# Branch A's intra-chunk tree: diagonal and fine levels kept in a compact 32-column tile, then expanded into `att`

A Trainium2 kernel in raw Bass, reviewed for correctness before it was run.

## The reference

~~~python
import math
import jax, jax.numpy as jnp
from jax import lax
import numpy as np
D_MODEL = 1024
BATCH = 1
SEQ = 512
DEPTH = 1
D_A = 512
HEAD_DIM_A = 128
N_HEADS_A = D_A // HEAD_DIM_A
CHUNK_A = 64
N_HEADS_B = 8
HEAD_DIM_B = 64
D_B = N_HEADS_B * HEAD_DIM_B
IDX_HEADS = 8
IDX_DIM = 64
TOPK_MAX = 256
Q_BLOCK = 128
N_BUCKETS = 32
MAX_DISTANCE = 128
ALPHA = (2 * DEPTH) ** 0.25
BETA = (8 * DEPTH) ** -0.25
LN_EPS = 1e-5
RMS_EPS = 1e-6
SPLITS = [D_A, D_A, D_A, D_A, D_B, D_B, D_B, D_B, IDX_HEADS * IDX_DIM, IDX_DIM, IDX_HEADS, D_MODEL, D_MODEL]
N_IN = sum(SPLITS)
kernel_name = "hgrn2_dsa_gated_hybrid_deepnorm"
def layer_norm(x, g, b):
    xf = x.astype(jnp.float32)
    mu = jnp.mean(xf, axis=-1, keepdims=True)
    var = jnp.mean(jnp.square(xf - mu), axis=-1, keepdims=True)
    return ((xf - mu) * lax.rsqrt(var + LN_EPS) * g.astype(jnp.float32) + b.astype(jnp.float32)).astype(x.dtype)
def t5_bucket(dist):
    max_exact = N_BUCKETS // 2
    d = jnp.maximum(dist, 0)
    df = jnp.maximum(d, 1).astype(jnp.float32)
    large = max_exact + (jnp.log(df / max_exact) / math.log(MAX_DISTANCE / max_exact)
                         * (N_BUCKETS - max_exact)).astype(jnp.int32)
    large = jnp.minimum(large, N_BUCKETS - 1)
    return jnp.where(d < max_exact, d, large)
def hgrn2_mix(q, f_logit, i, lb):
    B, L, _ = q.shape
    nc = L // CHUNK_A
    f32 = jnp.float32
    fl = f_logit.astype(f32)
    lbf = lb.astype(f32)
    log_f = jnp.logaddexp(jnp.log(lbf), jnp.log1p(-lbf) + jax.nn.log_sigmoid(fl))
    k = (1.0 - lbf) * jax.nn.sigmoid(-fl)
    def heads(t):
        return t.astype(f32).reshape(B, nc, CHUNK_A, N_HEADS_A, HEAD_DIM_A).transpose(1, 0, 3, 2, 4)
    qh, kh, vh, gh = heads(q), heads(k), heads(i), heads(log_f)
    bcum = jnp.cumsum(gh, axis=-2)
    causal = jnp.tril(jnp.ones((CHUNK_A, CHUNK_A), dtype=bool))[:, :, None]
    def step(S, inp):
        qc, kc, vc, bc = inp
        o_inter = jnp.einsum('bhtk,bhkv->bhtv', qc * jnp.exp(bc), S)
        diff = bc[:, :, :, None, :] - bc[:, :, None, :, :]
        decay = jnp.where(causal, jnp.exp(jnp.where(causal, diff, 0.0)), 0.0)
        scores = jnp.einsum('bhtk,bhtsk,bhsk->bhts', qc, decay, kc)
        o = o_inter + jnp.einsum('bhts,bhsv->bhtv', scores, vc)
        b_last = bc[:, :, -1:, :]
        S = jnp.exp(b_last[:, :, 0, :, None]) * S + jnp.einsum('bhsk,bhsv->bhkv', kc * jnp.exp(b_last - bc), vc)
        return S, o
    S0 = jnp.zeros((B, N_HEADS_A, HEAD_DIM_A, HEAD_DIM_A), f32)
    _, o = lax.scan(step, S0, (qh, kh, vh, bcum))
    return o.transpose(1, 0, 3, 2, 4).reshape(B, L, N_HEADS_A, HEAD_DIM_A)
def dsa_mix(q, k, v, q_idx, k_idx, w_idx, rel_bias):
    B, L, _ = q.shape
    f32 = jnp.float32
    topk = min(TOPK_MAX, L // 4)
    nb = L // Q_BLOCK
    kh = k.reshape(B, L, N_HEADS_B, HEAD_DIM_B)
    vh = v.reshape(B, L, N_HEADS_B, HEAD_DIM_B)
    kif = k_idx.astype(f32)
    key_pos = jnp.arange(L, dtype=jnp.int32)
    bidx = jnp.arange(B)[:, None, None]
    def to_blocks(t):
        return t.reshape(B, nb, Q_BLOCK, t.shape[-1]).transpose(1, 0, 2, 3)
    def block(args):
        qb, qib, wb, start = args
        qpos = start + jnp.arange(Q_BLOCK, dtype=jnp.int32)
        causal = key_pos[None, :] <= qpos[:, None]
        qi = qib.astype(f32).reshape(B, Q_BLOCK, IDX_HEADS, IDX_DIM)
        dots = jnp.einsum('bthd,bsd->bths', qi, kif) * (IDX_DIM ** -0.5)
        score = jnp.einsum('bth,bths->bts', wb.astype(f32) * (IDX_HEADS ** -0.5), jax.nn.relu(dots))
        score = jnp.where(causal[None], score, -jnp.inf)
        _, idx = lax.top_k(score, topk)
        valid = idx <= qpos[None, :, None]
        ks = kh[bidx, idx]
        vs = vh[bidx, idx]
        qh = qb.reshape(B, Q_BLOCK, N_HEADS_B, HEAD_DIM_B)
        logits = jnp.einsum('bthd,btkhd->bhtk', qh, ks).astype(f32) * (HEAD_DIM_B ** -0.5)
        bias = rel_bias[t5_bucket(qpos[None, :, None] - idx)].astype(f32)
        logits = logits + bias.transpose(0, 3, 1, 2)
        logits = jnp.where(valid[:, None], logits, -jnp.inf)
        p = jax.nn.softmax(logits, axis=-1)
        o = jnp.einsum('bhtk,btkhd->bthd', p.astype(vs.dtype), vs)
        return o.reshape(B, Q_BLOCK, D_B)
    starts = jnp.arange(nb, dtype=jnp.int32) * Q_BLOCK
    o = lax.map(block, (to_blocks(q), to_blocks(q_idx), to_blocks(w_idx), starts))
    return o.transpose(1, 0, 2, 3).reshape(B, L, D_B)
def hybrid_layer(x, w_in, b_in, w_up_a, w_up_b, w_out, lb, norm_a_g, rel_bias, ln_g, ln_b):
    B, L, _ = x.shape
    proj = jnp.einsum('bld,dn->bln', x, w_in) + b_in
    cuts = [int(c) for c in np.cumsum(SPLITS)[:-1]]
    qa, fa, ia, za, qb, kb, vb, zb, qi, ki, wi, ga, gb = jnp.split(proj, cuts, axis=-1)
    oa = hgrn2_mix(qa, fa, ia, lb)
    oa = oa * lax.rsqrt(jnp.mean(jnp.square(oa), axis=-1, keepdims=True) + RMS_EPS)
    oa = oa.reshape(B, L, D_A) * norm_a_g.astype(jnp.float32)
    ua = jnp.einsum('blc,cd->bld', (oa.astype(x.dtype) * jax.nn.silu(za)), w_up_a)
    ob = dsa_mix(qb, kb, vb, qi, ki, wi, rel_bias)
    ub = jnp.einsum('blc,cd->bld', ob * jax.nn.silu(zb), w_up_b)
    merged = jax.nn.sigmoid(ga) * ua + jax.nn.sigmoid(gb) * ub
    y = jnp.einsum('bld,de->ble', merged, w_out)
    return layer_norm(ALPHA * x + y, ln_g, ln_b)
def setup_inputs(seed: int = 0) -> dict:
    key = jax.random.key(seed)
    ks = jax.random.split(key, 12)
    f32 = jnp.float32
    x = jax.random.normal(ks[0], (BATCH, SEQ, D_MODEL), f32)
    w_in = jax.random.normal(ks[1], (DEPTH, D_MODEL, N_IN), f32) * D_MODEL ** -0.5
    b_in = jax.random.normal(ks[2], (DEPTH, N_IN), f32) * 0.02
    w_up_a = jax.random.normal(ks[3], (DEPTH, D_A, D_MODEL), f32) * (D_A ** -0.5) * BETA
    w_up_b = jax.random.normal(ks[4], (DEPTH, D_B, D_MODEL), f32) * (D_B ** -0.5) * BETA
    w_out = jax.random.normal(ks[5], (DEPTH, D_MODEL, D_MODEL), f32) * (D_MODEL ** -0.5) * BETA
    lb_logits = jax.random.normal(ks[6], (DEPTH, D_A), f32) * 0.5
    norm_a_g = 1.0 + 0.02 * jax.random.normal(ks[7], (DEPTH, D_A), f32)
    rel_bias = jax.random.normal(ks[8], (N_BUCKETS, N_HEADS_B), f32) * 0.5
    ln_g = 1.0 + 0.02 * jax.random.normal(ks[9], (DEPTH, D_MODEL), f32)
    ln_b = 0.02 * jax.random.normal(ks[10], (DEPTH, D_MODEL), f32)
    return {"x": x, "w_in": w_in, "b_in": b_in, "w_up_a": w_up_a, "w_up_b": w_up_b, "w_out": w_out,
            "lb_logits": lb_logits, "norm_a_g": norm_a_g, "rel_bias": rel_bias, "ln_g": ln_g, "ln_b": ln_b}
def reference(x, w_in, b_in, w_up_a, w_up_b, w_out, lb_logits, norm_a_g, rel_bias, ln_g, ln_b):
    lbs = jnp.cumsum(jax.nn.softmax(lb_logits.astype(jnp.float32), axis=0), axis=0)
    lbs = lbs - lbs[0:1]
    h = x
    for layer in range(DEPTH):
        h = hybrid_layer(h, w_in[layer], b_in[layer], w_up_a[layer], w_up_b[layer], w_out[layer],
                         lbs[layer], norm_a_g[layer], rel_bias, ln_g[layer], ln_b[layer])
    return h
_drawn_inputs = setup_inputs
def setup_inputs(seed=0):
    import zlib
    import numpy as np
    out = dict(_drawn_inputs(seed))
    spreads = {}
    factors = {'b_in': 8.0,
     'w_up_b': 2.876,
     'norm_a_g': 8.0,
     'rel_bias': 8.0,
     'ln_g': 2.845,
     'ln_b': 2.92}
    for name, (base, spread) in spreads.items():
        noise = np.random.default_rng([zlib.crc32(name.encode()), seed]).standard_normal(out[name].shape)
        drawn = base * np.exp(spread * noise) if base else spread * noise
        out[name] = __import__('jax').numpy.asarray(drawn.astype(out[name].dtype))
    for name, factor in factors.items():
        out[name] = (out[name] * factor).astype(out[name].dtype)
    return out
~~~

## The kernel before

This version passed the check below.

Parts that the change does not touch are left out, as marked.

~~~python
from contextlib import ExitStack
import numpy as np
import concourse.bass as bass
from concourse import mybir
F32 = mybir.dt.float32
F32R = mybir.dt.float32r
I32 = mybir.dt.int32
ALU = mybir.AluOpType
ACT = mybir.ActivationFunctionType
P = 128
D_MODEL, SEQ, DEPTH = 1024, 512, 1
D_A = D_B = 512
HEADS_A, HEADS_B, HEADS_I = 4, 8, 8
TOPK = min(256, SEQ // 4)
BUCKETS, MAX_DISTANCE = 32, 128
ALPHA = (2 * DEPTH) ** 0.25
LN_EPS, RMS_EPS = 1e-5, 1e-6
KT = D_MODEL // P
TB = SEQ // P
UW = 256
QSCALE = 64 ** -0.5
WSCALE = HEADS_I ** -0.5
NEG = -1e30
TAKEN = -3e38
F_FLOOR = -40.0
SEG = 64
NSEG = SEQ // SEG
LEVELS = (64, 32, 16, 8, 4, 2, 1)
UNITS = ["kiwi", "qi0", "qi1", "zb0", "zb1", "za0", "za1", "qb0", "kb0", "vb0", "qb1", "kb1", "vb1",
         "ia0", "ia1", "fa0", "fa1", "qa0", "qa1", "ga0", "ga1", "ga2", "ga3",
         "gb0", "gb1", "up0", "gb2", "up1", "gb3", "up2", "up3"]
NMAIN = len(UNITS)
NOUT = 4
NU = NMAIN + NOUT
COLUMNS = {"qa": 0, "fa": 512, "ia": 1024, "za": 1536, "qb": 2048, "kb": 2560, "vb": 3072, "zb": 3584,
           "qi": 4096, "ki": 4608, "wi": 4672, "ga": 4680, "gb": 5704}
WKI = 64 + HEADS_I
NPROJ = [sum(n != "kiwi" and not n.startswith("up") for n in UNITS[:u]) for u in range(NMAIN + 1)]
DOTS = [(b, h) for b in range(1, TB) for h in range(HEADS_I)]
ITEMS = [(b, 4 * g + h) for g in range(2) for b in range(TB) for h in range(4)]
GROUPS = [(g, b) for g in range(2) for b in range(TB)]
QK0 = len(DOTS)
TREE0 = QK0 + len(ITEMS)
N_CONSTS = 6
T5W = 3 * P
TREE = [("diag", 0), ("diag", 1), ("lv", 0), ("lv", 1), ("lv", 2), ("128", 0),
        ("lv", 3), ("256", 0), ("lv", 4), ("256", 1), ("lv", 5), ("lv", 6)]
NTREE = len(TREE)
Q_DOTS = 4 * 3
Q_ITEM = [39 + 2 * (i // 2) if i < 16 else 55 + 4 * ((i - 16) // 2) // 3 for i in range(len(ITEMS))]
Q_GROUP = [Q_ITEM[4 * n + 3] + 4 for n in range(len(GROUPS))]
Q_PREP = (64, 68)
Q_NEAR = (72, 78)
Q_TREE = (73, 82)
TREE_AT = (0, 0, 1, 1, 2, 3, 3, 4, 4, 5, 5, 6)
Q_MERGE = Q_TREE[1] + 10
LO_DVE = (0, 1) + tuple(range(Q_PREP[0] // 4 + 1, Q_MERGE // 4 + 2))
ROUNDS = TOPK // 8
DMA_SCRATCH, CONST_BYTES, ALIGNED = 4096, 128, 6144
FAR_COPIES = [sum(b >= 2 and h % 4 < 2 for b, h in ITEMS[:i + 1]) for i in range(len(ITEMS))]
def topk_rounds():
    plan = {}
    for b, first, per in ((1, 18, 1.8), (2, 27, 1.8), (3, 36, 1.8)):
        for r in range(ROUNDS):
            plan.setdefault(first + int(r / per), []).append((b, r))
    return plan
def hybrid_kernel(nc, x_t, x_tok, w_units, w_kiwi, b_cols, b_ia, b_vb, lb_cols, g_cols, rel_bias,
                  ln_g, ln_b, one_hot, ident, causal, tree_masks, out):
    with ExitStack() as ctx:
        def sb(name, shape, dt=F32, stack=ctx):
            return stack.enter_context(nc.sbuf_tensor(name, shape, dt))
        def sem(name):
            return ctx.enter_context(nc.semaphore(name))
# ... lines 74 to 129 left out
            x_raw = sb("x_raw", [P, KT, SEQ], stack=s)
        with ExitStack() as s:
            ln_gb = sb("ln_gb", [P, 2, D_MODEL], stack=s)
            x_res = sb("x_res", [P, TB, D_MODEL], stack=s)
        sb("over_2", [P, 6 * 1024])
        k_c = sb("k_c", [P, 2, 2 * SEQ])
        id_sb = sb("id_sb", [P, P])
        causal_sb = sb("causal_sb", [P, P])
        ones_sb = sb("ones_sb", [P, P])
        masks_sb = sb("masks_sb", [P, len(LEVELS) - 2, 64], I32)
        bias = sb("bias", [P, 2 * NMAIN])
        bias_q = sb("bias_q", [P, 2 * NMAIN])
        bias_ia, bias_vb = sb("bias_ia", [P, D_A]), sb("bias_vb", [P, D_B])
        w_idx = sb("w_idx", [P, TB, HEADS_I])
        lb = sb("lb", [P, 7, HEADS_A])
        g_a = sb("g_a", [P, HEADS_A])
        eps = sb("eps", [P, 2])
        best8 = sb("best8", [P, 8])
        nmax = sb("nmax", [P, 4])
        prob_sum, prob_rcp = sb("prob_sum", [P, 4]), sb("prob_rcp", [P, 4])
        stats, aggr, rstd = sb("stats", [P, TB, 2, 6]), sb("aggr", [P, TB, 2]), sb("rstd", [P, TB, 2])
        ps = [ctx.enter_context(nc.psum_tensor(f"bank{i}", [P, 512], F32)) for i in range(8)]
# ... lines 152 to 155 left out
        t5_row = nc.dram_tensor("t5_row", [HEADS_B, T5W], F32).ap()
# ... lines 157 to 177 left out
        out_out = [sem(f"out_out{j}") for j in range(2)]
        up_out = [sem(f"up_out{j}") for j in range(4)]
        w_idx_done, relu_used, pen_done = sem("w_idx_done"), sem("relu_used"), sem("pen_done")
        logit_pre, exp_done, rcp_done, norm_done = (sem(n) for n in ("logit_pre", "exp_done", "rcp_done", "norm_done"))
        z_sig, gate_a_done = sem("z_sig"), sem("gate_a_done")
        f_dve, f_act, cum_done, k_done = (sem(n) for n in ("forget_dve", "forget_act", "cum_done", "k_done"))
        seg_decay, rl_done, near_done = sem("seg_decay"), sem("rl_done"), sem("near_done")
        reset_set, far_done = sem("reset_set"), sem("far_done")
        dist_end, dist_done = sem("dist_end"), sem("dist_done")
        fac_done, qk_done = sem("fac_done"), sem("qk_done")
        sq_done, rms_done, branch_a = (sem(n) for n in ("sq_done", "rms_done", "branch_a"))
        o_hi_done, o_lo_done = sem("o_hi_done"), sem("o_lo_done")
        mix_done, m_hi_done, m_lo_done = (sem(n) for n in ("mix_done", "m_hi_done", "m_lo_done"))
        y_full, y_aggr = sem("y_full"), sem("y_aggr")
        ln_log, ln_rstd, y_done = sem("ln_log"), sem("ln_rstd"), sem("y_done")
        rounds = topk_rounds()
        def unit_width(u):
            return WKI if u < NMAIN and UNITS[u] == "kiwi" else UW
        def raw(u):
# ... lines 197 to 204 left out
        def wait_split_target(eng, u):
            gb3, up2, up3 = (UNITS.index(n) for n in ("gb3", "up2", "up3"))
            last = {NMAIN: gb3, NMAIN + 1: gb3, NMAIN + 2: up2, NMAIN + 3: up3}.get(u, u - 2)
            if last >= 1:
                eng.wait_ge(part_done, parts(last, 1))
        def parts(u, i):
            return 2 * u + i if u else 1
        def wait_lo(eng, u, n):
            if u in LO_DVE:
                eng.wait_ge(lo_dve, 4 * LO_DVE.index(u) + n)
            else:
                eng.wait_ge(lo_done, 4 * (u - sum(d < u for d in LO_DVE)) + n)
        def wait_proj_out(eng, name, i):
            eng.wait_ge(proj_out[i], NPROJ[UNITS.index(name)] + 1)
        def wait_log_out(eng, idx):
            eng.wait_ge(log_out[idx % 2], idx // 2 + 1)
        def wait_turn_out(eng, idx):
            eng.wait_ge(turn_out[idx % 2], idx // 2 + 1)
        def wait_tree_out(eng, p):
            wait_log_out(eng, TREE0 + NTREE * (p + 1) - 2)
            wait_log_out(eng, TREE0 + NTREE * (p + 1) - 1)
        def wait_lvl_multiplied(eng, p, lv):
            eng.wait_ge(log_full, TREE0 + NTREE * p + TREE.index(("lv", lv)) + 1)
        def items_at(q):
            return [i for i in range(len(ITEMS)) if Q_ITEM[i] == q]
        def groups_at(q):
            return [n for n in range(len(GROUPS)) if Q_GROUP[n] == q]
        def rows(h):
            return slice(64 * (h % 2), 64 * (h % 2) + 64)
        def queries(b):
            return slice(b * P, b * P + P)
        def tree_at(q):
            return [(p, n) for p in range(2) for n in range(NTREE) if Q_TREE[p] + TREE_AT[n] == q]
        def flat(ap):
            return ap.rearrange("p a t -> p (a t)")
        def groups(tile, h):
            return tile.rearrange("p (n w) -> p n w", w=2 * h)
        def strided(base, dims):
            return bass.AP(base.tensor, base.offset, [list(base.ap[0])] + dims)
        def forget_tiles(p):
            return (dec_1, log_1) if p else (dec, k_c)
        def att_blocks(a, h=None):
            step = SEQ + P
            if h is None:
                return strided(att[:, a, 0, 0:P], [[step, TB], [1, P]])
            return strided(att[:, a, 0, h:P], [[step, TB], [2 * h, 64 // h], [1, h]])
        def z_part(n):
            return (z_b if n < 4 else z_a)[:, n % 4, :]
        def wait_dist(eng, p, lv):
            eng.wait_ge(dist_done, 6 * p + lv)
        def part_out_at(q):
            u, i = (q // 4 - 1, 1) if q % 4 == 0 else (q // 4, 0)
            if u < 0 or q % 2 or not UNITS[u][2:].isdigit():
                return None
            return UNITS[u][:2], 2 * int(UNITS[u][2]) + i
# ... lines 260 to 269 left out
        def _(sp):
# ... lines 271 to 279 left out
            for u in range(2, NU):
# ... lines 281 to 287 left out
                if u == 5:
                    sp.wait_ge(row_out, 16)
                    slid = bass.AP(t5_row.tensor, t5_row.offset, [[1, P], [T5W, HEADS_B], [1, 2 * P]])
                    sp.dma_start(t5_turned[:], slid).then_inc(t5_in, 16)
            sp.wait_ge(recur_done, HEADS_A)
            sp.dma_start(ln_gb[:, 0, :], ln_g.partition_broadcast(P)).then_inc(ln_in, 16)
            sp.dma_start(ln_gb[:, 1, :], ln_b.partition_broadcast(P)).then_inc(ln_in, 16)
# ... lines 295 to 304 left out
        def _(pe):
            def split_product(dst, a_hi, a_lo, b_hi, b_lo, first, last):
                nc.tensor.matmul(dst, a_hi, b_hi, start=first, stop=False)
                nc.tensor.matmul(dst, a_hi, b_lo, start=False, stop=False)
# ... lines 309 to 365 left out
            def turn_wi():
                pe.wait_ge(wi_done, 1)
                pe.wait_ge(early_in, 32)
                for t in range(TB):
                    mm = nc.tensor.transpose(turn_bank[0][:, t * HEADS_I:(t + 1) * HEADS_I], wi_t[:, queries(t)],
                                             id_sb[64:WKI, 64:WKI])
                mm.then_inc(wi_turned, 1)
            def quarter_up(u, i, j):
                fill = 2 * (2 * int(UNITS[u][2]) + i) + j
                if fill < 2:
                    wait_log_out(pe, TREE0 + 2 * NTREE - 2 + fill)
                    pe.wait_ge(o_hi_done, 2 * (j + 1))
                    pe.wait_ge(o_lo_done, 2 * (j + 1))
                elif fill < 4:
                    wait_turn_out(pe, len(ITEMS) + HEADS_A - 4 + fill)
                else:
                    pe.wait_ge(up_out[fill % 4], fill // 4)
# ... lines 383 to 388 left out
                if j == 1:
                    mm.then_inc(part_done, 1)
            def log_slot(idx):
                if idx >= 2:
                    wait_log_out(pe, idx - 2)
                return log_bank[idx % 2]
            def dots(i):
# ... lines 396 to 404 left out
                nc.tensor.matmul(dst[:, 0:n], q_hl[:, h, queries(b)], k_lo2[:, 0:n],
                                 start=False, stop=True).then_inc(log_full, 1)
            def scores(i):
                b, h = ITEMS[i]
# ... lines 409 to 413 left out
                nc.tensor.matmul(dst[:, 0:n], q_b[rows(h), h // 2, queries(b)], k_b[rows(h), h // 2, 0:n],
                                 start=True, stop=True).then_inc(log_full, 1)
            def turn_probs(i):
                b, h = ITEMS[i]
# ... lines 418 to 420 left out
                for c in range(b + 1):
                    mm = nc.tensor.transpose(turn_bank[i % 2][:, queries(c)], prob[:, i % 4, queries(c)], id_sb[:])
                mm.then_inc(turn_full, 1)
            def attend(i):
                b, h = ITEMS[i]
# ... lines 426 to 433 left out
                for c in range(b + 1):
                    for e in range(2):
# ... lines 436 to 438 left out
                                              skip_group_check=True)
                        if c == b:
                            mm.then_inc(pv_done, 1)
            def tree(p, n):
                kind, m = TREE[n]
                idx = TREE0 + NTREE * p + n
                dst = log_slot(idx)
                if kind == "diag":
                    pe.wait_ge(k_done, 2 * (p + 1))
                    wait_proj_out(pe, f"qa{p}", m)
                    for t in range(TB):
                        mm = nc.tensor.matmul(dst[:, queries(t)], k_a[:, 2 * p + m, queries(t)],
                                              q_a[:, 2 * p + m, queries(t)], start=True, stop=True)
                elif kind == "lv":
                    if m == 0:
                        pe.wait_ge(near_done, 2 * p + 2)
                    else:
                        pe.wait_ge(qk_done, 2 * (6 * p + m))
                    for a in range(2):
                        for t in range(TB):
                            c = (a * TB + t) * 64
                            if m == 0:
                                parts = ((k_l[:, a, t * P:t * P + 64], q_r[:, a, t * P + 64:t * P + P], 0, 0),)
                            else:
                                key = k_c[:, (m - 1) % 2, a * SEQ + t * P:a * SEQ + t * P + P]
                                query = q_c[:, (m - 1) % 2, a, t * 64:t * 64 + 64]
                                parts = ((key, query, 0, 0),)
                                if m == 1:
                                    parts = ((key[:, 0:32], query[:, 0:32], 0, 0),
                                             (key[:, 64:96], query[:, 32:64], 64, 32))
                            for keys, later, row, col in parts:
                                mm = nc.tensor.matmul(dst[row:row + keys.shape[-1], c + col:c + col + later.shape[-1]],
                                                      keys, later, start=True, stop=True)
                elif kind == "128":
                    pe.wait_ge(far_done, 6 * p + 4)
                    for a in range(2):
                        for t in range(2):
                            mm = nc.tensor.matmul(dst[:, queries(2 * a + t)], far[:, 0, a, queries(t)],
                                                  far[:, 1, a, queries(t)], start=True, stop=True)
                else:
                    pe.wait_ge(far_done, 6 * p + 6)
                    for t in range(2):
                        mm = nc.tensor.matmul(dst[:, t * 256:t * 256 + 256], far[:, 2, m, queries(t)],
                                              far[:, 3, m, :], start=True, stop=True)
                mm.then_inc(log_full, 1)
            def recur(h):
                bank = out_bank[h % 2]
                pe.wait_ge(out_out[h % 2], len(GROUPS) // 2 + h // 2)
                wait_tree_out(pe, h // 2)
                if h == 0:
                    wait_proj_out(pe, "ia1", 0)
                    wait_proj_out(pe, "ia1", 1)
                for s in range(TB):
                    mm = nc.tensor.matmul(bank[:, s * P:SEQ], v_a[:, s, queries(h)], att[:, h % 2, s, s * P:SEQ],
                                          start=(s == 0), stop=(s == TB - 1), skip_group_check=True)
                mm.then_inc(recur_done, 1)
            def mean_square(h):
                i = len(ITEMS) + h
                pe.wait_ge(sq_done, h + 1)
                wait_turn_out(pe, i - 2)
                nc.tensor.matmul(turn_bank[i % 2][:], ones_sb[:], square[:, h % 2, :], start=True,
                                 stop=True).then_inc(turn_full, 1)
            def side(q):
                if q == 8:
# ... lines 503 to 519 left out
            def t5_table():
                pe.wait_ge(table_in, 32)
                pe.wait_ge(w_idx_done, 1)
                nc.tensor.matmul(turn_bank[0][0:HEADS_B, 0:T5W], rel_sb[:], hot_sb[:], start=True,
                                 stop=True).then_inc(table_full, 1)
            opening()
            for u, name in list(enumerate(UNITS))[2:]:
# ... lines 527 to 538 left out
            for half in range(2):
                wait_lo(pe, NMAIN + 2 * half + 1, 4)
                for t in range(TB):
                    bank = y_bank[half][t]
                    if half == 0 and t < 2:
                        pe.wait_ge(out_out[t], len(GROUPS) // 2 + 2)
                    elif half == 0:
                        pe.wait_ge(proj_out[t - 2], NPROJ[NMAIN])
                    else:
                        pe.wait_ge(up_out[t], 2 * KT // 4)
                    for k in range(KT):
# ... lines 550 to 554 left out
                        else:
                            mm = split_product(bank[:].rearrange("p (s n) -> p s n", s=2), *m,
                                               w_hi[:, :, k, :], w_lo[:, :, k, :], k == 0, k == KT - 1)
                    mm.then_inc(y_full, 1)
        @block.scalar
        def _(act):
# ... lines 561 to 574 left out
            def leave_bank(u, i):
# ... lines 576 to 614 left out
                else:
# ... lines 616 to 618 left out
                    elif tile >= 4:
                        act.wait_ge(mix_done, tile - 3)
                nc.scalar.activation(dst, proj_bank[i][:], func, bias=b_col, scale=scale).then_inc(proj_out[i], 1)
            def relu(i):
                b, h = DOTS[i]
# ... lines 624 to 627 left out
                nc.scalar.activation(relus[:, i % 2, 0:n], log_bank[i % 2][:, 0:n], ACT.Relu,
                                     scale=QSCALE).then_inc(log_out[i % 2], 1)
            def softmax_exp(i):
                b, h = ITEMS[i]
# ... lines 632 to 643 left out
            def forget(p, n):
# ... lines 645 to 663 left out
                else:
                    for a in range(2):
                        nc.scalar.activation(k_a[:, 2 * p + a, :], log_sig[:, 1, a * SEQ:a * SEQ + SEQ], ACT.Exp,
                                             bias=lb[:, 6, 2 * p + a:2 * p + a + 1]).then_inc(k_done, 1)
            def near_factors(p):
                act.wait_ge(cum_done, 2 * (p + 1))
                cp = cum[:, 2 * p:2 * p + 2, :]
                if p:
# ... lines 672 to 677 left out
                for dst, src in ((far_f[:, 0, :, 0:4:2], ends[:, :, 1:8:4]), (far_f[:, 1, :, 1:4:2], ends[:, :, 2:8:4]),
                                 (far_f[:, 2, :, 2:3], ends[:, :, 3:4]), (far_f[:, 3, :, 1:2], ends[:, :, 4:5])):
                    nc.scalar.activation(dst, src, ACT.Exp).then_inc(seg_decay, 1)
                nc.scalar.activation(q_r[:], cp, ACT.Exp).then_inc(rl_done, 1)
                act.wait_ge(dist_end, p + 1)
# ... lines 683 to 687 left out
                nc.scalar.activation(v[:, :, h:2 * h], v[:, :, h:2 * h], ACT.Exp).then_inc(fac_done, 1)
                nc.scalar.activation(v[:, :, 0:h], v[:, :, 0:h], ACT.Exp, scale=-1.0).then_inc(fac_done, 1)
            def tree_copy(p, n):
                kind, m = TREE[n]
                if kind == "diag" or (kind == "lv" and m >= 2):
                    return
                idx = TREE0 + NTREE * p + n
                act.wait_ge(log_full, idx + 1)
                bank = log_bank[idx % 2]
                if kind == "lv":
                    for d in range(2):
                        wait_log_out(act, TREE0 + NTREE * p + d)
                    h = LEVELS[m]
                    for row, col in ((0, 0),) if m == 0 else ((0, 0), (64, 32)):
                        keys = slice(row, row + h)
                        src = bank[keys, :].rearrange("p (a t n) -> p a t n", a=2, t=TB)[:, :, :, col:col + h]
                        base = att[keys, 0, 0, row + h:row + 2 * h]
                        ins = nc.scalar.activation(strided(base, [[TB * SEQ, 2], [SEQ + P, TB], [1, h]]), src, ACT.Copy)
                elif kind == "128":
                    for a in range(2):
                        ins = nc.scalar.activation(
                            strided(att[:, a, 0, P:2 * P], [[2 * (SEQ + P), 2], [1, P]]),
                            bank[:, 2 * a * P:2 * a * P + 2 * P].rearrange("p (t n) -> p t n", t=2), ACT.Copy)
                else:
                    ins = nc.scalar.activation(att[:, m, 0:2, 2 * P:SEQ],
                                               bank[:].rearrange("p (t n) -> p t n", t=2), ACT.Copy)
                ins.then_inc(log_out[idx % 2], 1)
            def squares(h):
                act.wait_ge(recur_done, h + 1)
                if h >= 2:
                    act.wait_ge(branch_a, h - 1)
                nc.scalar.activation(square[:, h % 2, :], out_bank[h % 2][:], ACT.Square).then_inc(sq_done, 1)
            def inverse_rms(h):
                i = len(ITEMS) + h
                act.wait_ge(turn_full, i + 1)
                nc.scalar.activation(square[:, h % 2, :], turn_bank[i % 2][:], ACT.Ln,
                                     bias=eps[:, 0:1]).then_inc(turn_out[i % 2], 1)
# ... lines 725 to 727 left out
            def round_merged(m):
                act.wait_ge(mix_done, m + 1)
                nc.scalar.activation(m_hi[:, m, :], mix[:, m % 2, :], ACT.Copy).then_inc(m_hi_done, 1)
            def side(q):
                for i in range(2 * (q - Q_DOTS), 2 * (q - Q_DOTS) + 2):
# ... lines 733 to 746 left out
                    if at == 2:
                        forget(p, 4)
                    if q == Q_NEAR[p] - 1:
                        near_factors(p)
                for p in range(2):
                    for lv in range(max(1, q - Q_TREE[p] + 2), min(6, q - Q_TREE[p] + 2) + 1):
                        level_factors(p, lv)
                for p, n in tree_at(q):
                    tree_copy(p, n)
                for h in range(HEADS_A):
                    if q == Q_TREE[h // 2] + 8:
                        squares(h)
                    if q == Q_TREE[h // 2] + 9:
                        inverse_rms(h)
            nc.scalar.preload_act_table_set("sigmoid_and_others")
            act.dma_start(kiwi_raw[:].rearrange("p k n -> p (k n)"), w_kiwi).then_inc(kiwi_in, 16)
            act.dma_start(bias[:], b_cols).then_inc(early_in, 16)
            act.dma_start(id_sb[:], ident).then_inc(early_in, 16)
            split_hi(0, 0)
            round_x(0)
# ... lines 767 to 779 left out
            for dst, src in ((lb[:, 0, :], lb_cols), (g_a[:], g_cols), (causal_sb[:], causal), (masks_sb[:], tree_masks),
                             (bias_ia[:], b_ia.partition_broadcast(P)), (bias_vb[:], b_vb.partition_broadcast(P))):
                act.dma_start(dst, src).then_inc(consts_in, 16)
            act.wait_ge(pool_set, 1)
            act.wait_ge(early_in, 32)
            for q in range(4 * NMAIN):
# ... lines 786 to 803 left out
                if Q_MERGE <= q < Q_MERGE + 4:
# ... lines 805 to 807 left out
                    nc.scalar.activation(flat(o_hi[:, 2 * j:2 * j + 2, :]), flat(z[:, 2 * j % 4:2 * j % 4 + 2, :]),
                                         ACT.Copy).then_inc(o_hi_done, 1)
                if Q_MERGE + 4 <= q < Q_MERGE + 8:
                    j = q - Q_MERGE - 4
# ... lines 812 to 829 left out
        def _(dve):
# ... lines 831 to 954 left out
            def forget(p, n):
# ... lines 956 to 972 left out
                else:
# ... lines 974 to 977 left out
                    for a in range(2):
                        nc.vector.tensor_tensor_scan(cum[:, 2 * p + a, :], reset[:], log_sig[:, a * SEQ:a * SEQ + SEQ],
                                                     0.0, ALU.mult, ALU.add).then_inc(cum_done, 1)
            def near_products(p):
                dve.wait_ge(rl_done, 2 * p + 2)
                dve.wait_ge(k_done, 2 * (p + 1))
                wait_proj_out(dve, f"qa{p}", 0)
                wait_proj_out(dve, f"qa{p}", 1)
                nc.vector.tensor_tensor(q_r[:], q_r[:], q_a[:, 2 * p:2 * p + 2, :], ALU.mult).then_inc(near_done, 1)
                nc.vector.tensor_tensor(k_l[:], k_l[:], k_a[:, 2 * p:2 * p + 2, :], ALU.mult).then_inc(near_done, 1)
            def far_factors(p):
                dve.wait_ge(seg_decay, 5 * (p + 1))
# ... lines 990 to 994 left out
            def far_products_128(p):
                dve.wait_ge(near_done, 2 * p + 2)
                if p:
                    dve.wait_ge(log_full, TREE0 + NTREE)
                for kind, (src, quad0) in enumerate(((k_l, 0), (q_r, 2))):
                    for a in range(2):
                        s4 = src[:, a, :].rearrange("p (b s t) -> p b s t", b=2, t=SEG)[:, :, quad0:quad0 + 2, :]
                        f4 = far_f[:, kind, a, :].rearrange("p (b s) -> p b s", b=2)
                        nc.vector.tensor_tensor(far[:, kind, a, :].rearrange("p (b s t) -> p b s t", b=2, t=SEG), s4,
                                                f4.unsqueeze(3).broadcast_to([P, 2, 2, SEG]),
                                                ALU.mult).then_inc(far_done, 1)
            def far_products_256(p):
                for kind, (src, half) in enumerate(((k_l, 0), (q_r, 256)), 2):
                    s4 = src[:, :, half:half + 256].rearrange("p a (s t) -> p a s t", t=SEG)
                    nc.vector.tensor_tensor(far[:, kind, :, :].rearrange("p a (s t) -> p a s t", t=SEG), s4,
                                            far_f[:, kind, :, :].unsqueeze(3).broadcast_to([P, 2, 4, SEG]),
                                            ALU.mult).then_inc(far_done, 1)
            def end_distance(p):
                if p:
                    dve.wait_ge(far_done, 6)
                    wait_lvl_multiplied(dve, 0, 0)
                c = flat(cum[:, 2 * p:2 * p + 2, :]).rearrange("p (s t) -> p s t", t=SEG)
                dve.wait_ge(cum_done, 2 * (p + 1))
                nc.vector.tensor_tensor(flat(k_l[:]).rearrange("p (s t) -> p s t", t=SEG),
                                        c[:, :, SEG - 1:SEG].broadcast_to([P, 2 * NSEG, SEG]), c,
# ... lines 1020 to 1024 left out
            def level_products(p, lv):
# ... lines 1026 to 1035 left out
                nc.vector.tensor_tensor(flat(q_c[:, ring]).rearrange("p (n t) -> p n t", t=h), v[:, :, h:2 * h],
                                        q[:, :, h:2 * h], ALU.mult).then_inc(qk_done, 1)
                nc.vector.tensor_tensor(groups(k_c[:, ring, :], h)[:, :, 0:h], v[:, :, 0:h], k[:, :, 0:h],
                                        ALU.mult).then_inc(qk_done, 1)
            def tree_place(p, n):
                kind, m = TREE[n]
                if kind in ("128", "256") or (kind == "lv" and m < 2):
                    return
                idx = TREE0 + NTREE * p + n
                bank = log_bank[idx % 2]
                dve.wait_ge(log_full, idx + 1)
                if kind == "diag":
                    if p:
                        dve.wait_ge(recur_done, m + 1)
                    else:
                        dve.wait_ge(k_done, 4)
                    nc.vector.tensor_tensor(att_blocks(m), bank[:].rearrange("p (t n) -> p t n", t=TB),
                                            id_sb[:].unsqueeze(1).broadcast_to([P, TB, P]),
                                            ALU.mult).then_inc(log_out[idx % 2], 1)
                    return
                h = LEVELS[m]
                link_level(p, m)
                for a in range(2):
                    src = strided(bank[:, a * 256:a * 256 + 256], [[64, TB], [h, 64 // h], [1, h]])
                    mask = strided(masks_sb[:, m - 2, :], [[0, TB], [h, 64 // h], [1, h]])
                    ins = nc.vector.copy_predicated(att_blocks(a, h), mask, src)
                ins.then_inc(log_out[idx % 2], 1)
            def link_level(p, lv):
                wait_log_out(dve, TREE0 + NTREE * p + TREE.index(("lv", lv - 1)))
            def gate_branch_a(h):
                dve.wait_ge(rms_done, h + 1)
                for name in ("za0", "za1"):
                    wait_proj_out(dve, name, 0)
                    wait_proj_out(dve, name, 1)
                root = square[:, h % 2, :]
                nc.vector.tensor_tensor(root, out_bank[h % 2][:], root, ALU.mult).then_inc(out_out[h % 2], 1)
                dve.wait_ge(out_out[h % 2], len(GROUPS) // 2 + h // 2 + 1)
                nc.vector.scalar_tensor_tensor(out=z_a[:, h, :], in0=root, scalar=g_a[:, h:h + 1], in1=z_a[:, h, :],
                                               op0=ALU.mult, op1=ALU.mult).then_inc(branch_a, 1)
            def split_lo(u, j):
                dve.wait_ge(hi_done, 2 * u + j // 2 + 1)
# ... lines 1077 to 1087 left out
            def merge(m):
                u = UNITS.index(f"up{m // 2}")
                dve.wait_ge(part_done, parts(u, m % 2))
                dve.wait_ge(gate_a_done, m // 2 + 1)
                wait_proj_out(dve, f"gb{m // 2}", m % 2)
# ... lines 1093 to 1096 left out
                mx, gb = mix[:, m % 2, :], g_b[:, m % 4, :]
                nc.vector.tensor_tensor(mx, up_bank[fa][:], gate_a[:, m, :], ALU.mult).then_inc(up_out[fa], 1)
                nc.vector.tensor_tensor(gb, up_bank[fb][:], gb, ALU.mult).then_inc(up_out[fb], 1)
                dve.wait_ge(up_out[fa], m // 2 + 1)
                dve.wait_ge(up_out[fb], m // 2 + 1)
# ... lines 1102 to 1189 left out
            dve.wait_ge(early_in, 32)
            nc.vector.tensor_scalar(bias_q[:], bias[:], QSCALE, None, ALU.mult).then_inc(bias_q_done, 1)
            for q in range(4 * NMAIN):
                side(q)
# ... lines 1194 to 1205 left out
            for t in range(TB):
# ... lines 1207 to 1211 left out
                for c in (slice(0, 512), slice(512, 1024)):
# ... lines 1213 to 1215 left out
                    nc.vector.scalar_tensor_tensor(out=y, in0=y, scalar=rstd[:, t, 1:2], in1=ln_gb[:, 1, c],
                                                   op0=ALU.mult, op1=ALU.add).then_inc(y_done, 1)
        @block.gpsimd
        def _(pool):
            nc.gpsimd.memset(ones_sb[:], 1.0 / P)
            nc.gpsimd.memset(eps[:, 0:1], RMS_EPS)
            nc.gpsimd.memset(eps[:, 1:2], LN_EPS).then_inc(pool_set, 1)
            def split_lo(u, j):
                pool.wait_ge(hi_done, 2 * u + j // 2 + 1)
                k = slice(2 * j, 2 * j + 2)
                nc.gpsimd.tensor_tensor(split_target(u, kiwi_lo, x_lo, w_lo)[:, k, :], raw(u)[:, k, :],
                                        split_target(u, kiwi_hi, x_hi, w_hi)[:, k, :].bitcast(F32),
                                        ALU.subtract).then_inc(lo_done, 1)
            def bias_and_penalty(i):
                b, h = ITEMS[i]
                if i == 0:
                    pool.wait_ge(consts_in, 16 * N_CONSTS)
                if h % 4 == 0:
                    pool.wait_ge(t5_done, h // 4 + 1)
                if h == 0 and b:
                    pool.wait_ge(pen_done, b)
                if i >= 2:
                    wait_log_out(pool, QK0 + i - 2)
                n = (b + 1) * P
                if b >= 2 and h % 4 < 2:
                    nc.gpsimd.tensor_copy(logit[:, i % 2, 0:n - 2 * P], pen[b][:, 0:n - 2 * P]).then_inc(logit_far, 1)
                band = min(n, 2 * P)
                nc.gpsimd.tensor_tensor(logit[:, i % 2, n - band:n], t5[:, h, 2 * P - band:],
                                        pen[b][:, n - band:] if b else causal_sb[:], ALU.add).then_inc(logit_pre, 1)
            def make_reset():
                pool.wait_ge(pen_done, TB - 1)
                nc.gpsimd.memset(far_f[:], 1.0).then_inc(reset_set, 1)
                nc.gpsimd.memset(reset[:], 1.0).then_inc(reset_set, 1)
                pool.wait_ge(reset_set, 2)
                nc.gpsimd.memset(reset[:, 0:SEQ:SEG], 0.0).then_inc(reset_set, 1)
            def side(q):
                j = q % 4
                u = q // 4 + 1
                if u >= 2 and u not in LO_DVE:
                    for piece in ((0,), (1, 2), (3,), ())[j]:
                        split_lo(u, piece)
                if q == Q_ITEM[0] - 1:
                    bias_and_penalty(0)
                    bias_and_penalty(1)
                for i in items_at(q):
                    if i + 2 < len(ITEMS):
                        bias_and_penalty(i + 2)
                if q == Q_PREP[0] - 1:
                    make_reset()
            for q in range(4 * NMAIN):
                side(q)
            for u in range(NMAIN + 1, NU):
                for j in range(4):
                    split_lo(u, j)
def t5_one_hot():
    d = np.arange(T5W) - (P - 1)
    exact = BUCKETS // 2
    large = exact + (np.log(np.maximum(d, 1).astype(np.float32) / np.float32(exact))
                     / np.float32(np.log(MAX_DISTANCE / exact)) * (BUCKETS - exact)).astype(np.int32)
    bucket = np.where(d < exact, np.maximum(d, 0), np.minimum(large, BUCKETS - 1))
    hot = np.zeros((BUCKETS, T5W), np.float32)
    hot[bucket, np.arange(T5W)] += 1.0
    hot[BUCKETS - 1] -= 1.0
    return hot
def tree_level_masks():
    key, n = np.arange(P)[:, None], np.arange(64)[None, :]
    return np.stack([(key // (2 * h) == n // h) & (key % (2 * h) < h) for h in LEVELS[2:]], 1).astype(np.int32)
def kernel(**inputs):
    import concourse.bacc as bacc
    from concourse.bass_utils import run_bass_kernel_spmd
    a = {k: np.asarray(v) for k, v in inputs.items()}
    x, w_in, b_in = a["x"][0], a["w_in"][0], a["b_in"][0]
    def unit(rows_by_tile):
        return rows_by_tile.reshape(KT, P, -1).transpose(1, 0, 2).reshape(P, -1)
    units, b_cols = [], np.zeros((P, 2 * NMAIN), np.float32)
    for u, name in enumerate(UNITS):
# ... lines 1292 to 1317 left out
    args = [nc.dram_tensor(f"in_{k}", v.shape, mybir.dt.from_np(v.dtype), kind="ExternalInput").ap()
            for k, v in arrays.items()]
    out = nc.dram_tensor("out_0", (TB, P, D_MODEL), F32, kind="ExternalOutput").ap()
# ... lines 1321 to 1324 left out
~~~

## The change

The diagonal and the five finest levels (16 down to 1) only touch 32x32 blocks on the diagonal. They are therefore multiplied block by block and gathered in a compact tile, `att_d`, with one `copy_predicated` per level covering both heads. GpSimd clears `att_d` and the diagonal blocks of `att` once. ScalarE then copies the four finished 32-row groups into `att` with `expand`. This merges the two diagonal steps into one, shrinks the VectorE work and the masks, and takes VectorE off `att` entirely.

~~~diff
--- before.py
+++ after.py
@@ -42,18 +42,18 @@
 QK0 = len(DOTS)
 TREE0 = QK0 + len(ITEMS)
 N_CONSTS = 6
 T5W = 3 * P
-TREE = [("diag", 0), ("diag", 1), ("lv", 0), ("lv", 1), ("lv", 2), ("128", 0),
+TREE = [("diag", 0), ("lv", 0), ("lv", 1), ("lv", 2), ("128", 0),
         ("lv", 3), ("256", 0), ("lv", 4), ("256", 1), ("lv", 5), ("lv", 6)]
 NTREE = len(TREE)
 Q_DOTS = 4 * 3
 Q_ITEM = [39 + 2 * (i // 2) if i < 16 else 55 + 4 * ((i - 16) // 2) // 3 for i in range(len(ITEMS))]
 Q_GROUP = [Q_ITEM[4 * n + 3] + 4 for n in range(len(GROUPS))]
 Q_PREP = (64, 68)
 Q_NEAR = (72, 78)
 Q_TREE = (73, 82)
-TREE_AT = (0, 0, 1, 1, 2, 3, 3, 4, 4, 5, 5, 6)
+TREE_AT = (0, 1, 1, 2, 3, 3, 4, 4, 5, 5, 6)
 Q_MERGE = Q_TREE[1] + 10
 LO_DVE = (0, 1) + tuple(range(Q_PREP[0] // 4 + 1, Q_MERGE // 4 + 2))
 ROUNDS = TOPK // 8
 DMA_SCRATCH, CONST_BYTES, ALIGNED = 4096, 128, 6144
@@ -135,9 +135,10 @@
         k_c = sb("k_c", [P, 2, 2 * SEQ])
         id_sb = sb("id_sb", [P, P])
         causal_sb = sb("causal_sb", [P, P])
         ones_sb = sb("ones_sb", [P, P])
-        masks_sb = sb("masks_sb", [P, len(LEVELS) - 2, 64], I32)
+        masks_sb = sb("masks_sb", [P, (len(LEVELS) - 2) * 16 + 32], I32)
+        att_d = sb("att_d", [P, 2, TB, 32])
         bias = sb("bias", [P, 2 * NMAIN])
         bias_q = sb("bias_q", [P, 2 * NMAIN])
         bias_ia, bias_vb = sb("bias_ia", [P, D_A]), sb("bias_vb", [P, D_B])
         w_idx = sb("w_idx", [P, TB, HEADS_I])
@@ -183,8 +184,9 @@
         f_dve, f_act, cum_done, k_done = (sem(n) for n in ("forget_dve", "forget_act", "cum_done", "k_done"))
         seg_decay, rl_done, near_done = sem("seg_decay"), sem("rl_done"), sem("near_done")
         reset_set, far_done = sem("reset_set"), sem("far_done")
         dist_end, dist_done = sem("dist_end"), sem("dist_done")
+        att_zero, att_done = sem("att_zero"), sem("att_done")
         fac_done, qk_done = sem("fac_done"), sem("qk_done")
         sq_done, rms_done, branch_a = (sem(n) for n in ("sq_done", "rms_done", "branch_a"))
         o_hi_done, o_lo_done = sem("o_hi_done"), sem("o_lo_done")
         mix_done, m_hi_done, m_lo_done = (sem(n) for n in ("mix_done", "m_hi_done", "m_lo_done"))
@@ -242,13 +244,12 @@
         def strided(base, dims):
             return bass.AP(base.tensor, base.offset, [list(base.ap[0])] + dims)
         def forget_tiles(p):
             return (dec_1, log_1) if p else (dec, k_c)
-        def att_blocks(a, h=None):
-            step = SEQ + P
-            if h is None:
-                return strided(att[:, a, 0, 0:P], [[step, TB], [1, P]])
-            return strided(att[:, a, 0, h:P], [[step, TB], [2 * h, 64 // h], [1, h]])
+        def att_blocks(a):
+            return strided(att[:, a, 0, 0:P], [[SEQ + P, TB], [1, P]])
+        def later_halves(h):
+            return strided(att_d[:, 0, 0, h:], [[32, 2 * TB], [2 * h, 16 // h], [1, h]])
         def z_part(n):
             return (z_b if n < 4 else z_a)[:, n % 4, :]
         def wait_dist(eng, p, lv):
             eng.wait_ge(dist_done, 6 * p + lv)
@@ -444,12 +445,17 @@
                 idx = TREE0 + NTREE * p + n
                 dst = log_slot(idx)
                 if kind == "diag":
                     pe.wait_ge(k_done, 2 * (p + 1))
-                    wait_proj_out(pe, f"qa{p}", m)
-                    for t in range(TB):
-                        mm = nc.tensor.matmul(dst[:, queries(t)], k_a[:, 2 * p + m, queries(t)],
-                                              q_a[:, 2 * p + m, queries(t)], start=True, stop=True)
+                    wait_proj_out(pe, f"qa{p}", 0)
+                    wait_proj_out(pe, f"qa{p}", 1)
+                    for a in range(2):
+                        for t in range(TB):
+                            c = (a * TB + t) * 32
+                            for i in range(0, P, 32):
+                                block = slice(t * P + i, t * P + i + 32)
+                                mm = nc.tensor.matmul(dst[i:i + 32, c:c + 32], k_a[:, 2 * p + a, block],
+                                                      q_a[:, 2 * p + a, block], start=True, stop=True)
                 elif kind == "lv":
                     if m == 0:
                         pe.wait_ge(near_done, 2 * p + 2)
                     else:
@@ -461,12 +467,15 @@
                                 parts = ((k_l[:, a, t * P:t * P + 64], q_r[:, a, t * P + 64:t * P + P], 0, 0),)
                             else:
                                 key = k_c[:, (m - 1) % 2, a * SEQ + t * P:a * SEQ + t * P + P]
                                 query = q_c[:, (m - 1) % 2, a, t * 64:t * 64 + 64]
-                                parts = ((key, query, 0, 0),)
                                 if m == 1:
                                     parts = ((key[:, 0:32], query[:, 0:32], 0, 0),
                                              (key[:, 64:96], query[:, 32:64], 64, 32))
+                                else:
+                                    c = (a * TB + t) * 16
+                                    parts = [(key[:, 32 * i:32 * i + 32], query[:, 16 * i:16 * i + 16], 32 * i, 0)
+                                             for i in range(4)]
                             for keys, later, row, col in parts:
                                 mm = nc.tensor.matmul(dst[row:row + keys.shape[-1], c + col:c + col + later.shape[-1]],
                                                       keys, later, start=True, stop=True)
                 elif kind == "128":
@@ -482,8 +491,9 @@
                                               far[:, 3, m, :], start=True, stop=True)
                 mm.then_inc(log_full, 1)
             def recur(h):
                 bank = out_bank[h % 2]
+                pe.wait_ge(att_done, 4 * (h // 2 + 1))
                 pe.wait_ge(out_out[h % 2], len(GROUPS) // 2 + h // 2)
                 wait_tree_out(pe, h // 2)
                 if h == 0:
                     wait_proj_out(pe, "ia1", 0)
@@ -693,11 +703,13 @@
                     return
                 idx = TREE0 + NTREE * p + n
                 act.wait_ge(log_full, idx + 1)
                 bank = log_bank[idx % 2]
+                if p:
+                    act.wait_ge(recur_done, 2)
+                else:
+                    act.wait_ge(att_zero, 1)
                 if kind == "lv":
-                    for d in range(2):
-                        wait_log_out(act, TREE0 + NTREE * p + d)
                     h = LEVELS[m]
                     for row, col in ((0, 0),) if m == 0 else ((0, 0), (64, 32)):
                         keys = slice(row, row + h)
                         src = bank[keys, :].rearrange("p (a t n) -> p a t n", a=2, t=TB)[:, :, :, col:col + h]
@@ -711,8 +723,17 @@
                 else:
                     ins = nc.scalar.activation(att[:, m, 0:2, 2 * P:SEQ],
                                                bank[:].rearrange("p (t n) -> p t n", t=2), ACT.Copy)
                 ins.then_inc(log_out[idx % 2], 1)
+            def expand(p):
+                wait_tree_out(act, p)
+                if p:
+                    act.wait_ge(recur_done, 2)
+                else:
+                    act.wait_ge(att_zero, 1)
+                for i in range(0, P, 32):
+                    block = strided(att[i:i + 32, 0, 0, i:i + 32], [[TB * SEQ, 2], [SEQ + P, TB], [1, 32]])
+                    nc.scalar.activation(block, att_d[i:i + 32], ACT.Copy).then_inc(att_done, 1)
             def squares(h):
                 act.wait_ge(recur_done, h + 1)
                 if h >= 2:
                     act.wait_ge(branch_a, h - 1)
@@ -752,8 +773,11 @@
                     for lv in range(max(1, q - Q_TREE[p] + 2), min(6, q - Q_TREE[p] + 2) + 1):
                         level_factors(p, lv)
                 for p, n in tree_at(q):
                     tree_copy(p, n)
+                for p in range(2):
+                    if q == Q_TREE[p] + 7:
+                        expand(p)
                 for h in range(HEADS_A):
                     if q == Q_TREE[h // 2] + 8:
                         squares(h)
                     if q == Q_TREE[h // 2] + 9:
@@ -1045,24 +1069,19 @@
                 bank = log_bank[idx % 2]
                 dve.wait_ge(log_full, idx + 1)
                 if kind == "diag":
                     if p:
-                        dve.wait_ge(recur_done, m + 1)
+                        dve.wait_ge(att_done, 4)
                     else:
-                        dve.wait_ge(k_done, 4)
-                    nc.vector.tensor_tensor(att_blocks(m), bank[:].rearrange("p (t n) -> p t n", t=TB),
-                                            id_sb[:].unsqueeze(1).broadcast_to([P, TB, P]),
-                                            ALU.mult).then_inc(log_out[idx % 2], 1)
+                        dve.wait_ge(att_zero, 1)
+                    mask = strided(masks_sb[:, 16 * (len(LEVELS) - 2):], [[0, 2 * TB], [1, 32]])
+                    nc.vector.copy_predicated(att_d[:].rearrange("p a t n -> p (a t) n"), mask,
+                                              strided(bank[:], [[32, 2 * TB], [1, 32]])).then_inc(log_out[idx % 2], 1)
                     return
                 h = LEVELS[m]
-                link_level(p, m)
-                for a in range(2):
-                    src = strided(bank[:, a * 256:a * 256 + 256], [[64, TB], [h, 64 // h], [1, h]])
-                    mask = strided(masks_sb[:, m - 2, :], [[0, TB], [h, 64 // h], [1, h]])
-                    ins = nc.vector.copy_predicated(att_blocks(a, h), mask, src)
-                ins.then_inc(log_out[idx % 2], 1)
-            def link_level(p, lv):
-                wait_log_out(dve, TREE0 + NTREE * p + TREE.index(("lv", lv - 1)))
+                src = strided(bank[:], [[16, 2 * TB], [h, 16 // h], [1, h]])
+                mask = strided(masks_sb[:, 16 * (m - 2):], [[0, 2 * TB], [h, 16 // h], [1, h]])
+                nc.vector.copy_predicated(later_halves(h), mask, src).then_inc(log_out[idx % 2], 1)
             def gate_branch_a(h):
                 dve.wait_ge(rms_done, h + 1)
                 for name in ("za0", "za1"):
                     wait_proj_out(dve, name, 0)
@@ -1247,8 +1266,15 @@
                 nc.gpsimd.memset(far_f[:], 1.0).then_inc(reset_set, 1)
                 nc.gpsimd.memset(reset[:], 1.0).then_inc(reset_set, 1)
                 pool.wait_ge(reset_set, 2)
                 nc.gpsimd.memset(reset[:, 0:SEQ:SEG], 0.0).then_inc(reset_set, 1)
+            def clear_att():
+                pool.wait_ge(cum_done, 4)
+                pool.wait_ge(k_done, 4)
+                nc.gpsimd.memset(att_d[:], 0.0)
+                for a in range(2):
+                    ins = nc.gpsimd.memset(att_blocks(a), 0.0)
+                ins.then_inc(att_zero, 1)
             def side(q):
                 j = q % 4
                 u = q // 4 + 1
                 if u >= 2 and u not in LO_DVE:
@@ -1261,8 +1287,10 @@
                     if i + 2 < len(ITEMS):
                         bias_and_penalty(i + 2)
                 if q == Q_PREP[0] - 1:
                     make_reset()
+                if q == Q_TREE[0] - 1:
+                    clear_att()
             for q in range(4 * NMAIN):
                 side(q)
             for u in range(NMAIN + 1, NU):
                 for j in range(4):
@@ -1277,10 +1305,11 @@
     hot[bucket, np.arange(T5W)] += 1.0
     hot[BUCKETS - 1] -= 1.0
     return hot
 def tree_level_masks():
-    key, n = np.arange(P)[:, None], np.arange(64)[None, :]
-    return np.stack([(key // (2 * h) == n // h) & (key % (2 * h) < h) for h in LEVELS[2:]], 1).astype(np.int32)
+    key, n = np.arange(P)[:, None] % 32, np.arange(32)[None, :]
+    levels = [(key // (2 * h) == n[:, 0:16] // h) & (key % (2 * h) < h) for h in LEVELS[2:]]
+    return np.concatenate(levels + [key == n], 1).astype(np.int32)
 def kernel(**inputs):
     import concourse.bacc as bacc
     from concourse.bass_utils import run_bass_kernel_spmd
     a = {k: np.asarray(v) for k, v in inputs.items()}
~~~

## The check

The check is the build for the chip, then a run in the instruction-level simulator with its race detector on. The run must end, and the outputs must be finite and agree with the reference within bounds. The ways it can end:

A. it passes
B. a data race: two accesses to the same memory (SBUF, PSUM or DRAM) that nothing orders, a PSUM bank conflict among them
C. a semaphore race: a wait that different increments can meet, or an increment or clear that is not ordered with a wait and can change what the wait sees
D. deadlock or hang: instructions wait on each other for ever, whether the build finds the cycle, the simulator stops, or the run times out
E. NaN or inf turns up in an output or on the way
F. wrong values: finite, but they differ from the reference by more than the check allows
G. a read of memory that was never written or still holds another tile's data, or an access out of bounds
H. the build refuses the kernel: no space, an operand or instruction that the hardware rules do not allow, or a check of the builder such as low-precision accumulation
I. the chip stops the program with an error

## The review, before the run

**Indices and layout.** For h ≤ 16, a group of 2h lies inside one 32-block, so `query[:, 16 * i:16 * i + 16]` holds exactly the later-half queries of block i. Bank column `(a * TB + t) * 16 + g*h + r` goes to `att_d` column `2h*g + h + r`, which `later_halves(h)` gives. The mask width is 5*16+32 = 112 in both `masks_sb` and `tree_level_masks`, and the diagonal mask starts at 80. The level masks plus `key == n` cover each pair key ≤ query once. The lower half keeps the zero from `clear_att`, in p=1 too. Safe.

**PSUM.** The diagonal step fills 256 columns and a fine level 128, over all four 32-row groups, so VectorE reads only written columns. Every matmul is start and stop, so cleared bits harm nothing. Output rows 32 and 96 are new. The Trainium skill (TensorE: Matmul & The Clock Gate) allows column tiles at 0/32/64/96.

**Bank ring with NTREE = 11.** TREE0 = 56, so p=0 uses 56..66 and p=1 uses 67..77. `wait_log_out` goes by global parity, so an odd NTREE is harmless. `quarter_up` now waits for 76 and 77, bank 0 and bank 1. `wait_tree_out` takes the last two indices of each pass. Safe.

**`att`.** GpSimd clears it after `cum_done` 4 and `k_done` 4, the last VectorE and ScalarE steps of forget(1). ScalarE waits `att_zero` in p=0 and `recur_done` 2 in p=1. PE's `recur` waits `att_done` 4 or 8, which is four increments per `expand`. Level 64, level 32 and `expand` write disjoint blocks. The old VectorE write also followed a `log_full` wait, hence PE's earlier work, and the GpSimd clear has no such wait of its own. If `att` shares bytes with a tile PE reads late, that may be exposed; the overlay lines are not shown.

**`att_d` across engines.** The p=0 diagonal waits `att_zero`; the p=1 diagonal waits `att_done` 4. `expand` waits both last `log_out` values. Safe.

**`att_d` inside VectorE.** This deserves the least trust. `link_level`, which made each level wait for the previous level's `log_out`, is deleted. The only wait a level has left in `tree_place` is `dve.wait_ge(log_full, idx + 1)`, which gives order through PE's `log_slot`, which waits for idx-2.
- diag n=0 to lv2 n=3: PE's n=2 waited for n=0. Ordered.
- lv2 n=3, lv3 n=5, lv4 n=7, lv5 n=9: each is two slots after the last. Ordered.
- lv5 n=9 to lv6 n=10: PE's n=10 waits only for n=8, a ScalarE copy. Nothing in the ring waits for n=9.

lv5 (h=2) writes columns 2 and 3 of every four; lv6 (h=1) writes 1 and 3. Column 3 is in both access patterns, on all partitions. The masks are disjoint in value, but the patterns overlap.

The kernel elsewhere puts self-waits on such pairs. `make_reset` waits `reset_set` 2 between two overlapping memsets on one engine, and `gate_branch_a` waits on its own `out_out`. The Trainium skill (VectorE: DVE Perf Modes) says the drain after a VectorE instruction is not a visibility fence.

An indirect order could exist. If `level_products(p, 6)` stands after lv5's `tree_place` in the hidden VectorE `side`, PE's `qk_done` wait would cover lv5. ScalarE's `side` issues its level work before its tree work; the same order on VectorE leaves the pair open.

**Deadlock.** GpSimd at q=72 needs only forget(1), which starts around q=68. `expand` at Q_TREE+7 follows lv6 at +6 and precedes `squares` at +8. No cycle seen.

**Space.** `masks_sb` shrinks by 832 bytes per partition and `att_d` adds 1024, a net +192. This is probably fine, though the total is not visible.

**Numerics.** The same fp32 products land in the same places.

Chances: A 0.38, B 0.47, C 0.02, D 0.03, E 0.01, F 0.02, G 0.02, H 0.04, I 0.01.

Forecast: B

## The result

The version failed with a data race.

~~~text
RaceCondition: Single-core race (core 0)
WRITE(att_d) without proper synchronization with prior op WRITE(att_d) which is DVE instruction #413, but this WRITE is only synchronized with DVE instructions through #412.
Prior Instruction I-4896 : DVE CopyPredicated wait:S[log_full]>=77 out=[dt.float32@att_d_set+2:[[256, 128], [4, 64], [1, 2]]] in=[dt.int32@masks_sb_set+48:[[112, 128], [0, 8], [1, 16]], dt.float32@bank2_set:[[512, 128], [1, 128]]]  update:S[log_out0]++1
Current Instruction I-4898 : DVE CopyPredicated wait:S[log_full]>=78 out=[dt.float32@att_d_set+1:[[256, 128], [2, 128]]] in=[dt.int32@masks_sb_set+64:[[112, 128], [0, 8], [1, 16]], dt.float32@bank3_set:[[512, 128], [1, 128]]]  update:S[log_out1]++1
~~~

## The repair

A later version passed the same check. Against the failing version:

~~~diff
--- before.py
+++ after.py
@@ -1071,18 +1071,20 @@
                 if kind == "diag":
                     if p:
                         dve.wait_ge(att_done, 4)
                     else:
                         dve.wait_ge(att_zero, 1)
                     mask = strided(masks_sb[:, 16 * (len(LEVELS) - 2):], [[0, 2 * TB], [1, 32]])
                     nc.vector.copy_predicated(att_d[:].rearrange("p a t n -> p (a t) n"), mask,
                                               strided(bank[:], [[32, 2 * TB], [1, 32]])).then_inc(log_out[idx % 2], 1)
                     return
+                before = ("lv", m - 1) if m > 2 else ("diag", 0)
+                wait_log_out(dve, TREE0 + NTREE * p + TREE.index(before))
                 h = LEVELS[m]
                 src = strided(bank[:], [[16, 2 * TB], [h, 16 // h], [1, h]])
                 mask = strided(masks_sb[:, 16 * (m - 2):], [[0, 2 * TB], [h, 16 // h], [1, h]])
                 nc.vector.copy_predicated(later_halves(h), mask, src).then_inc(log_out[idx % 2], 1)
             def gate_branch_a(h):
                 dve.wait_ge(rms_done, h + 1)
                 for name in ("za0", "za1"):
                     wait_proj_out(dve, name, 0)
                     wait_proj_out(dve, name, 1)
~~~

## Why

The fault is in `tree_place`: the change deleted `link_level(p, m)` and put no order in its place for the last pair of levels. Before, each fine level waited for the previous level's `log_out`. Afterwards a level waits only with `dve.wait_ge(log_full, idx + 1)`.

The message can be tied to its trip. `DOTS` has 24 entries and `ITEMS` has 32, so `TREE0` is 56. With `NTREE` = 11 the second pass (p=1) uses indices 67 to 77.
- `S[log_full]>=77` is index 76, n=9, `("lv", 5)`. Its mask offset 48 is 16*(5-2).
- `S[log_full]>=78` is index 77, n=10, `("lv", 6)`. Its mask offset 64 is 16*(6-2).

`later_halves(2)` starts at column 2 with `[4, 64], [1, 2]`, so it covers columns 2 and 3 of every four. `later_halves(1)` starts at column 1 with `[2, 128]`, so it covers columns 1 and 3. Column 3 of every four lies in both outputs, on all 128 partitions.

The remaining order runs through PE. `log_slot` makes PE wait for `log_out` of idx-2, and `log_full` carries that to VectorE.
- PE's n=2 waited for the diagonal (n=0), and PE issues n=3 later, so lv2 is ordered after the diagonal.
- lv2, lv3, lv4 and lv5 stand at n=3, 5, 7 and 9. Each is two slots after the one before, so each is ordered after it.
- lv6 at n=10 follows lv5 at n=9 directly. Its matmuls wait for n=8, `("256", 1)`, which ScalarE copies out. Nothing on that path waits for lv5's copy.

The tool therefore finds lv6 ordered with VectorE only through #412, while lv5 is #413. A wait by PE on `qk_done` for level 6 would give such a bound if `level_products(1, 6)` stands just before lv5. That part of VectorE's `side` is left out, so this is an inference.

The repair adds two lines: `before = ("lv", m - 1) if m > 2 else ("diag", 0)` and `wait_log_out(dve, TREE0 + NTREE * p + TREE.index(before))`. For lv6 in p=1 the second line waits for index 76, which means `log_out[0]` at 76 // 2 + 1 = 39. The even indices 0 to 76 give exactly 39 increments, and the ring lets them come only in order. The wait is therefore met only when lv5's copy has completed.

This is a real order between the two writes, not merely an annotation. It restores the old link, but lv2's predecessor is now the diagonal, the earlier VectorE writer of `att_d`, where the old code named ScalarE's `("lv", 1)`. By the ring count above, the waits for m = 2 to 5 add no order that was missing. Only m = 6 needs it. A version with the wait for m = 6 alone is not run.

The new PSUM layout, the masks, `clear_att`, `expand` and the `att` waits are unchanged in the passing version, so none of them had to change for the check to pass.

The evidence does not settle why the report names p=1. The ring leaves the same gap in p=0, at indices 65 and 66. Other waits, by VectorE between those two instructions or by PE before lv6's matmuls, may close it; the lines that would show them are left out.

## On a chip

This is not settled. The level masks select different elements in the shared column (for column 4g+3, rows 4g and 4g+1 in lv5 and row 4g+2 in lv6), so if a predicated copy leaves unselected elements untouched, the code shows no harm; if it writes back old contents it has read, lv6 could restore stale values over lv5's. The Trainium skill (VectorE: DVE Perf Modes) says the drain between VectorE instructions does not make a dependent read safe, but nothing shown says how a predicated copy treats unselected elements.

## The review in hindsight

The review named the pair and the letter. The deciding step was to treat the deleted `link_level` as an order that had to be found again, and to walk the ring index by index: "PE's n=10 waits only for n=8, a ScalarE copy. Nothing in the ring waits for n=9." It then compared the two access patterns, found column 3 in both, and did not let the disjoint masks close the case.

It also looked for an indirect route that could have covered lv5, a later `level_products(p, 6)` reaching PE through `qk_done`. It noted that level work first, the order ScalarE uses, would leave the pair open on VectorE. The reported bound, VectorE through #412 with lv5 at #413, fits that.

The review did not say which pass would be named. The ring leaves the same gap in both passes, and the visible code does not decide it.

## What to carry to other kernels

When a change deletes a same-engine wait, list every pair of overlapping accesses it ordered and find another path for each, index by index. A ring of two banks orders an instruction with the one two slots back, so two neighbouring entries that write the same tile from the same engine are not ordered by it. Compare access patterns for overlap, since the race detector here flagged predicated writes whose masks were disjoint.
